# A change to a kernel

A Trainium2 kernel in raw Bass. Each change is traced through the code before it is run; then its result is given, and at the end why.

## The inputs

From the reference program:

~~~python
D_MODEL = 1024
BATCH = 1
SEQ = 512
DEPTH = 1
MEM_LEN = 256
EPS = 1e-6
SSD_INNER = 2 * D_MODEL
SSD_HEAD_DIM = 64
SSD_HEADS = SSD_INNER // SSD_HEAD_DIM
SSD_GROUPS = 4
SSD_HPG = SSD_HEADS // SSD_GROUPS
SSD_STATE = 128
SSD_CONV = 5
SSD_CHUNK = 128
SSD_XBC = SSD_INNER + 2 * SSD_GROUPS * SSD_STATE
ATTN_HEAD_DIM = 64
ATTN_Q_HEADS = D_MODEL // ATTN_HEAD_DIM
ATTN_KV_HEADS = 4
ATTN_GQA = ATTN_Q_HEADS // ATTN_KV_HEADS
ATTN_WIDTH = ATTN_Q_HEADS * ATTN_HEAD_DIM
ATTN_KV_WIDTH = ATTN_KV_HEADS * ATTN_HEAD_DIM
ATTN_WINDOW = 128
ATTN_BLOCK = 128
ROPE_THETA = 10000.0
XATTN_HEADS = 4
XATTN_HEAD_DIM = D_MODEL // XATTN_HEADS
FFN_HIDDEN = ((8 * D_MODEL + 3 * 256 - 1) // (3 * 256)) * 256
IN_SPLITS = (SSD_INNER, SSD_XBC, SSD_HEADS, SSD_HEADS, ATTN_WIDTH, ATTN_KV_WIDTH, ATTN_KV_WIDTH, 2 * D_MODEL)
IN_WIDTH = SSD_INNER + SSD_XBC + 2 * SSD_HEADS + ATTN_WIDTH + 2 * ATTN_KV_WIDTH + 2 * D_MODEL
D_MIX = D_MODEL
HGRN_W = D_MIX // 2
HGRN_HEADS = 4
def setup_inputs(seed=0):
    out = dict(first_inputs(seed))
    for name, value in second_inputs(seed + 1).items():
        if name != "x":
            out[name + "_2"] = value
    return out
def setup_inputs(seed=0):
    import zlib
    import numpy as np
    out = dict(_drawn_inputs(seed))
    spreads = {}
    factors = {'ssd_norm_g': 4.028,
     'attn_sink': 8.0,
     'norm_xattn_g': 8.0,
     'norm_mem_g': 8.0,
     'norm_ffn_g': 2.973,
     'ffn1_norm_2': 5.291,
     'mix_norm_2': 2.78,
     'lb_param_2': 8.0,
     'hgrn_out_norm_2': 8.0,
     'xattn_norm_2': 8.0,
     'mem_norm_2': 8.0,
     'ffn2_norm_2': 22.592,
     'final_norm_2': 8.077}
    for name, (base, spread) in spreads.items():
        noise = np.random.default_rng([zlib.crc32(name.encode()), seed]).standard_normal(out[name].shape)
        drawn = base * np.exp(spread * noise) if base else spread * noise
        out[name] = __import__('jax').numpy.asarray(drawn.astype(out[name].dtype))
    for name, factor in factors.items():
        out[name] = (out[name] * factor).astype(out[name].dtype)
    return out
~~~

## The kernel

This version passes the check below. Parts that the changes do not touch are left out, as marked.

~~~python
from contextlib import ExitStack
import concourse.bass as bass
from concourse import mybir
F32 = mybir.dt.float32
F32R = mybir.dt.float32r
I32 = mybir.dt.int32
ACT = mybir.ActivationFunctionType
ALU = mybir.AluOpType
AX = mybir.AxisListType
P = 128
S = 512
BASE = 17408
# ... lines 13 to 25 left out
    def up(self, engine, name, events, by):
        if name not in self.sems:
            self.sems[name] = self.make("s_" + name)
        self.count[name] = self.count.get(name, 0) + by
        for event in events:
            self.when[event] = (self.sems[name], self.count[name])
        if by == 1:
            self.latest[engine] = (self.sems[name], self.count[name])
        return self.sems[name], by
    def at(self, *event):
        if event not in self.when:
            assert not self.full, event
            return NONE
        return self.when[event]
# ... lines 40 to 46 left out
    def wait_ge(self, sem, n):
        if n and self.seen.get(id(sem), 0) < n:
            self.seen[id(sem)] = n
            self.engine.wait_ge(sem, n)
# ... lines 51 to 68 left out
def build(nc, io, scr):
    with ExitStack() as ctx:
# ... lines 71 to 74 left out
        T = Counts(lambda name: ctx.enter_context(nc.semaphore(name)))
        at = T.at
# ... lines 77 to 86 left out
        xT = at_kb(56, [P, 8, S], name="xT")
# ... lines 88 to 166 left out
        tmp = Ring([at_kb(104 + i * 2, [P, S], name="T") for i in range(4)])
# ... lines 168 to 181 left out
        def chunk(c):
            return slice(c * P, (c + 1) * P)
# ... lines 184 to 189 left out
        def columns(w, i, c0=0):
            return [(io[w], c0 + 512 * i, 512)]
        weights("k", [(io["w_in"], 6208, 256)], 8, "mix")
        weights("q0", columns("w_in", 0, 5184), 8, "mix")
        weights("v", [(io["w_in"], 6464, 256)], 8, "mix", nat=True)
# ... lines 195 to 199 left out
        weights("dt", [(io["w_in"], 5120, P)], 8, "mix")
        for n, c0 in (("ga", 7744), ("gs", 6720)):
            for i in range(2):
                weights(f"{n}{i}", columns("w_in", i, c0), 8, "mix")
        for i in range(2):
            weights(f"ba{i}", columns("w_branch_attn", i), 8, "o")
        for i in range(4):
            weights(f"z{i}", columns("w_in", i), 8, "mix", nat=True)
        for i in range(4):
            weights(f"mkv1{i}", columns("w_xattn_kv", i), 8, "m1", nat=i >= 2, ntok=256)
        for i in range(4):
            weights(f"mkv2{i}", columns("w_kv_mem_2", i), 8, "m2", nat=i >= 2, ntok=256)
        for i in range(2):
            weights(f"bs{i}", columns("w_branch_ssd", i), 16, "y")
        for i in range(2):
            weights(f"mo{i}", columns("w_mix_out", i), 8, "g")
        for i in range(2):
            weights(f"xq1{i}", columns("w_xattn_q", i), 8, "xat")
        for i in range(2):
            weights(f"xo1{i}", columns("w_xattn_out", i), 8, "xo1", order=(4, 6, 0, 2) if i else None)
        def ffn_weights(tag, g, gc, u, uc, down):
            for i in range(11):
                weights(f"{tag}{i}", [(io[g], gc + 256 * i, 256), (io[u], uc + 256 * i, 256)], 8, tag)
            for i in range(2):
                weights(f"{tag}d{i}", columns(down, i), 22, "h" + tag)
        ffn_weights("fa", "w_ffn_in", 0, "w_ffn_in", 2816, "w_ffn_out")
        ffn_weights("fb", "ffn1_gate_2", 0, "ffn1_up_2", 0, "ffn1_down_2")
        for n, i in (("hf", 1), ("hq", 0), ("hi", 2), ("hg", 3), ("hc", 5), ("hu", 6), ("hb", 4)):
            weights(n, columns("w_in_2", i), 8, "mix2", nat=n == "hi")
        for i in range(2):
            weights(f"ho{i}", columns("w_out_2", i), 8, "w2", order=(0, 4, 6, 2))
        for i in range(2):
            weights(f"xq2{i}", columns("w_q_mem_2", i), 8, "xat2")
        for i in range(2):
            weights(f"xo2{i}", columns("w_o_mem_2", i), 8, "xo2", order=(4, 6, 0, 2) if i else None)
        ffn_weights("fc", "ffn2_gate_2", 0, "ffn2_up_2", 0, "ffn2_down_2")
        NS = len(slots)
        X8h, X8l = [xh[:, k, :] for k in range(8)], [xl[:, k, :] for k in range(8)]
        OPERAND = {n: (X8h, X8l) for n in ("mix", "xat", "fa", "fb", "mix2", "xat2", "fc")}
        OPERAND["o"] = [oh[:, k, :] for k in range(8)], [ol[:, k, :] for k in range(8)]
        for i in (1, 2):
            OPERAND[f"m{i}"] = [mh[i][:, k, :] for k in range(8)], [ml[i][:, k, :] for k in range(8)]
        OPERAND["y"] = [y[:] for y in yh], [y[:] for y in yl]
        OPERAND["g"] = [gh[:, k, :] for k in range(8)], [gl[:, k, :] for k in range(8)]
        OPERAND["xo1"] = OPERAND["xo2"] = [x[:] for x in xoh], [x[:] for x in xol]
        OPERAND["hfa"] = OPERAND["hfb"] = OPERAND["hfc"] = [h[:] for h in hh], [h[:] for h in hl]
        OPERAND["w2"] = [w[:] for w in wh], [w[:] for w in wl]
# ... lines 247 to 253 stand in the diff
        def step(kind, *args):
            if kind == "mark":
                pay()
            ORDER.append((kind, args))
        def pay():
            while owed:
                owed.pop(0)()
        def load_to(j):
            while loaded[0] < min(j, NS):
                step("load", loaded[0])
                loaded[0] += 1
        def split_to(j):
            while ready[0] < min(j, NS):
                load_to(ready[0] + NR)
                step("w_hi", ready[0])
                if ready[0] < 4:
                    step("w_lo", ready[0])
                else:
                    soon(1, "w_lo", ready[0])
                ready[0] += 1
        def pump():
            old, aged[:] = list(aged), []
            if jobs:
                old.append(jobs.pop(0))
            for f in old:
                more = f()
                if callable(more):
                    aged.append(more)
            for what in tails:
                step(*what)
            tails.clear()
        def flush():
            pay()
            while jobs or aged:
                settle()
                pump()
            settle()
        def soon(points, *what):
            delayed.append([points, what])
        def point():
            due = [d for d in delayed if d[0] == 0]
            delayed[:] = [[d[0] - 1, d[1]] for d in delayed if d[0]]
            for d in sorted(due, key=lambda d: d[1][0] != "w_lo"):
                if callable(d[1][0]):
                    d[1][0](*d[1][1:])
                else:
                    step(*d[1])
# ... lines 301 to 354 left out
        def later(points, what):
            late.append(lambda: soon(points, what))
        def residual(tag, base):
            def evict(m):
# ... lines 359 to 364 left out
                if tag == "fin" and k in ON_POOL:
# ... lines 366 to 709 left out
            drain(scan)
            step("mark", "ssd")
            mean()
            beside.append([turn_y(0, 4), 2.0, 0.0])
        scan = start(ssd(), 3.6)
        for g in range(4):
            if g == 3:
                start(prepare(1, 4), 4)
            gemm(f"z{g}", ev_z(g))
        pace[0] = 0.5
        scan[1] = 1.9
        memory(1)
        memory(2)
        pace[0] = 1.0
        step("mark", "mem")
        start(turn_y(4, 16), 4)
        def ev_late():
            while posts:
                yield
            for _ in range(4):
                yield
            step("mark", "post")
            step("gs_load")
        start(ev_late(), 4)
        def ev_bs(base):
            def evict(m):
                tmp.new("bs", base + m)
                step("bs_out", base + m)
                soon(1, "bs_lo", base + m)
            return evict
        gemm("bs0", ev_bs(0))
        gemm("bs1", ev_bs(4))
        step("mark", "bs")
        gemm("mo0", residual("xat", 0))
        gemm("mo1", residual("xat", 4))
        def cross(tag, out):
            later(1, norm("xat" if tag == 1 else "xat2", wide=False))
            step("mark", f"cross{tag}")
            step("kv_load", tag)
            for i in range(8):
                soon(5 + i, "kv_split", tag, i)
                soon(6 + i, "kv_lo", tag, i)
            def heads(hs):
                for h in hs:
                    for half in range(2):
                        side.new("xs", tag, h, half)
                        step("x_scores", tag, h, half)
# ... lines 757 to 763 stand in the diff
                        step("x_turn" if what[0] == "t" else "x_pv", tag, h, i)
                    if what == "t2":
                        step("x_scale", tag, 3)
                    yield
            def ev_xq(base):
                def evict(m):
                    step("xq_out", tag, base + m)
                return evict
            gemm(f"xq{tag}0", ev_xq(0))
            first = start(heads((0, 1)), 2)
            gemm(f"xq{tag}1", ev_xq(4))
            drain(first)
            pay()
            second = start(heads((2, 3)), 4)
            for _ in range(2):
                next(second[0])
                point()
            step("mark", f"heads{tag}")
            gemm(f"xo{tag}0", residual(out, 0))
            gemm(f"xo{tag}1", residual(out, 4))
        def ffn(tag, out):
            if tag == "fb":
                def first():
                    side.new("rms", "fb")
                    side.new("rms", "fb2")
                    step("two_rms")
                    def both():
                        side.new("spread", "fb2")
                        step("mark", "Rfb2")
                        step("spread", "fb2")
                        def scale():
                            side.new("spread", "fb")
                            step("mark", "Rfb")
                            step("spread", "fb")
                            for k in range(8):
                                soon(1 + 2 * k, "x_scaled", k)
                        soon(3, scale)
                    soon(3, both)
                later(2, first)
            else:
                later(1, norm(tag))
            step("mark", f"{tag}")
            for i in range(11):
                def evict(m, i=i):
                    if m < 2:
                        tmp.new("gate", tag, 2 * i + m)
                        step("ffn_gate", tag, 2 * i + m)
# ... lines 811 to 837 left out
        def ev_silu(kind):
            def evict(m):
                step("h_out", kind, m)
                def job():
                    tmp.new("hs", kind, m)
# ... lines 843 to 906 left out
                yield
        gemm("hf", ev_f)
        gemm("hq", ev_silu("q"))
        rec = start(recur(), 1.75)
        gemm("hi", lambda m: step("i_out", m))
        gemm("hg", ev_silu("g"))
        gemm("hc", lambda m: step("c_out", m))
        gemm("hu", ev_u)
        gemm("hb", ev_b)
        step("mark", "rec")
        gemm("ho0", residual("xat2", 0), last=rec)
        settle()
        gemm("ho1", residual("xat2", 4))
        cross(2, "fc")
        ffn("fc", "fin")
        def tile_done(m, half):
            k = 4 + m
            step("half_sum", k, half)
            if half == 0:
                tmp.new("sq", "fin", k)
            step("half_square", k, half)
        ids = G["fcd1"]["ids"]
        for j, i in enumerate(ids):
            split_to(i + 3)
            for m in range(4) if i != ids[-1] else ():
                if j == 0:
                    main.new("fcd1", m)
                step("mm", "fcd1", j, m)
                pay()
                run_beside(0.25)
        settle()
        for half, banks in ((0, (0, 1, 2)), (1, (3, 0, 2))):
            for what, bank_ in zip(("rms", "last", "fin"), banks):
                main.new(what, "half", half, among=(bank_,))
        for m in range(4):
            side.new("later half", m)
        for half in range(2):
            for m in range(4):
                step("mm_half", m, half)
                pay()
                owed.append(lambda m=m, half=half: tile_done(m, half))
                if half == 1 and m == 1:
                    step("half_mean", 0)
                if half == 1 and m == 2:
                    step("half_inverse", 0)
        step("half_spread", 0)
        pay()
# ... lines 954 to 969 stand in the diff
        RNS = {tag: (Rn1, 1.0 / 1024) for tag in ("xat", "fa", "fb", "xat2", "fc", "fin")}
        RNS.update({"mix": (Rn, 1.0 / 1024), "mix2": (Rn, 1.0 / 1024), "m1": (Rmn, 1.0 / 1024), "m2": (Rmn, 1.0 / 1024),
                    "h": (small[:, 20:24], 1.0 / 128)})
        RES = {"mix": (None, None, "mix"), "xat": ("bs", None, "xat"), "fa": ("heads1", None, "ffn"),
               "fb": ("fad", None, "both"), "mix2": ("fbd", 0.5, "mix_2"), "xat2": ("rec", None, "xat_2"),
               "fc": ("heads2", None, "ffn2_2"), "fin": ("fcd", 0.5, None)}
        SUM_OF = {"xat": "mo", "fa": "xo1", "fb": "fad", "mix2": "fbd", "xat2": "ho", "fc": "xo2", "fin": "fcd"}
        BEFORE = {"xat": "x again", "fa": "xat", "fb": "fa", "mix2": "fb", "xat2": "mix2", "fc": "xat2", "fin": "fc"}
        SILU = {"q": (hq_, 0.5 * 128 ** -0.5), "g": (sg, 0.5)}
        LEVEL = (64, 32, 16, 8, 4, 2, 1)
        ENGINES = ("pe", "act", "dve", "pool")
        def conv_buffer(j):
            if j < 16:
                return stg[(j // 4) % 2][:, j % 4, :]
            return BT[:, j - 16, :] if j < 20 else CT[:, j - 20, :]
        def tensor(e, w):
            def up(name, *events):
                return T.up("pe", name, events, 1)
            def mm(out, l, r, start, stop, skip=False):
                return e.matmul(out, l, r, start=start, stop=stop, skip_group_check=skip)
            def weight_tile(name, j, m):
                g = G[name]
                i, n = g["ids"][j], g["n"]
                u, b = main(name, m)
                h, l = whi[i % NH], wlo[i % NH]
                xh_, xl_ = OPERAND[g["X"]]
                out = b[:, 0:n] if g["nat"] else b[:, 0:g["ntok"]]
                last = i == g["ids"][-1] or (name == "fcd1" and i == g["ids"][-2])
                w.wait_ge(*at("w lo", i))
                if j == 0:
                    w.wait_ge(*free(main, "main", u))
                for kk in range(2):
                    k = slots[i][1] + kk
                    first = j == 0 and kk == 0
                    w.wait_ge(*at("x lo", g["X"], k))
                    if g["nat"]:
                        a, c = xh_[k][:, chunk(m)], xl_[k][:, chunk(m)]
                        mm(out, a, h[:, kk, 0:n], first, False)
                        mm(out, a, l[:, kk, 0:n], False, False)
                        ins = mm(out, c, h[:, kk, 0:n], False, last and kk == 1)
                    else:
                        a, c = h[:, kk, chunk(m)], l[:, kk, chunk(m)]
                        mm(out, a, xh_[k], first, False)
                        mm(out, a, xl_[k], False, False)
                        ins = mm(out, c, xh_[k], False, last and kk == 1)
                if last and m == g["M"] - 1:
                    ins.then_inc(*up("gemm", ("full", name, m), ("w used", i)))
# ... lines 1017 to 1034 left out
            def half_tile(m, half):
# ... lines 1036 to 1039 left out
                cols = slice(256 * half, 256 * half + 256)
# ... lines 1041 to 1045 left out
                for kk in range(2):
# ... lines 1047 to 1049 left out
                    mm(out, a, xh_[k][:, cols], half == 1 and kk == 0, False, skip=half == 0)
                    mm(out, a, xl_[k][:, cols], False, False, skip=half == 0)
                    ins = mm(out, c, xh_[k][:, cols], False, kk == 1, skip=half == 0)
# ... lines 1053 to 1064 left out
            def half_spread(half):
                for what in ("last", "fin"):
                    u, b = main(what, "half", half)
                    w.wait_ge(*free(main, "main", u))
                    w.wait_ge(*at("half rn", half))
                    across_partitions(b, Rn1[:, 2 * half:2 * half + 2], 256).then_inc(*up("spread", ("half spread", what, half)))
# ... lines 1071 to 1083 left out
            def scores(i, pair):
                kv, n = ITEMS[i]
                k0, k1 = keys(i)
                for r in (2 * pair, 2 * pair + 1):
# ... lines 1088 to 1092 left out
                    w.wait_ge(*at("k there", kv))
# ... lines 1094 to 1124 left out
            def dt_turn():
# ... lines 1126 to 1128 left out
                w.wait_ge(*at("dt there"))
# ... lines 1130 to 1255 left out
            def select(h, li):
# ... lines 1257 to 1261 left out
                for c in range(4):
# ... lines 1263 to 1265 left out
                    for o in (0, 64):
                        cols = slice(c * P + o, c * P + o + 64)
                        ins = mm(b[o:o + 64, cols], t[:, cols], t[:, cols], True, True)
# ... lines 1269 to 1305 left out
            for kind, args in ORDER:
                if kind == "mark":
                    T.mark("pe", args[0])
                elif kind in does:
                    does[kind](*args)
        def scalar(e, w):
            def up(name, *events):
                return T.up("act", name, events, 1)
# ... lines 1314 to 1317 left out
            def x_in(k):
                if k in BY_ACT_IN:
                    e.dma_start(xT[:, k, :], io["xT"][chunk(k), :]).then_inc(*T.up("act", f"d_x_early{k}", [("x in", k)], 16))
# ... lines 1321 to 1333 left out
            def x_split(tag, k):
# ... lines 1335 to 1348 left out
                copy(xh[:, k, :], xT[:, k, :], g).then_inc(*up("x_hi", ("x hi", tag, k)))
            def square(tag, k):
                n, t = tmp("sq", tag, k)
                src, wide, gain = xT[:, k, :], S, 1.0
# ... lines 1353 to 1452 left out
            def dt_out():
# ... lines 1454 to 1457 left out
                copy(t[0:64, :], b[0:64, :]).then_inc(*up("dt_there", ("dt there",), ("main", "free", u)))
# ... lines 1459 to 1477 left out
            def cum():
# ... lines 1479 to 1484 left out
                for n, rows in (("cumF", slice(0, 32)), ("cumB", slice(32, 64))):
# ... lines 1486 to 1568 left out
            def kv_split(tag, i):
# ... lines 1570 to 1572 left out
                w.wait_ge(*at("xk there" if i < 4 else "xv there", tag))
# ... lines 1574 to 1630 left out
            def h_silu(kind, m):
                n, t = tmp("hs", kind, m)
                dst, c = SILU[kind]
                w.wait_ge(*free(tmp, "tmp", n))
                w.wait_ge(*at("h out", kind, m))
                e.activation(t[:], dst[:, m, :], ACT.Tanh, scale=0.5 / c).then_inc(*up("mixer2_act", ("h tanh", kind, m)))
            def i_out(m):
                u, b = main("hi", m)
                for other in ("pe", "dve", "pool"):
                    w.wait_ge(*at(other, "mixer2"))
                w.wait_ge(*at("rn", "mix2"))
                w.wait_ge(*at("full", "hi", m))
                copy(vi[:, m, :], b[:], Rn[:, m:m + 1]).then_inc(*up("v_in", ("v in", m), ("main", "free", u)))
            def u_first(m):
                n, t = tmp("u", m)
                w.wait_ge(*at("u out", m))
                copy(cu[:, m, :], t[:], V("cw2", 3 * m + 2)).then_inc(*up("u_first", ("u conv", m, 0)))
            def b_split(m):
                n, t = tmp("b", m)
                w.wait_ge(*at("b conv", m))
                copy(wh[4 + m][:], t[:]).then_inc(*up("branch_hi", ("w2 hi", 4 + m)))
            def level(h, li):
                n, t = W(h, li)
                w.wait_ge(*at("level in", h, li))
                e.activation(t[:], t[:], ACT.Exp).then_inc(*up("level_exp", ("level exp", h, li)))
            def ends(h):
                last = v4(bb[:, h, :])
                w.wait_ge(*at("ke in", h))
                e.activation(ke[:], ke[:], ACT.Exp).then_inc(*up("head_act", ("ke exp", h)))
                if h:
                    w.wait_ge(*at("h read", h - 1))
                    w.wait_ge(*at("h state", h - 1, 3))
                e.activation(qb_[:], bb[:, h, :], ACT.Exp).then_inc(*up("head_act", ("qb exp", h)))
                e.activation(dec[:], last[:, :, 127], ACT.Exp).then_inc(*up("head_act", ("dec", h)))
            def ke_turn(h):
                u, b = side("ke", h)
                w.wait_ge(*at("ke turn", h))
                if h:
                    w.wait_ge(*at("h states", h - 1))
                copy(kN[:, 0:384], b[:, 0:384]).then_inc(*up("head_act", ("kN", h), ("side", "free", u)))
            def h_read(h):
                u, b = side("ho", h)
                w.wait_ge(*at("h read", h))
                if h:
                    w.wait_ge(*at("h normed", h - 1))
                copy(acc[:], b[:]).then_inc(*up("head_act", ("h o", h), ("side", "free", u)))
                w.wait_ge(*at("h o", h))
                if h:
                    w.wait_ge(*at("w2 lo", h - 1))
                e.activation(osq[:], acc[:], ACT.Square).then_inc(*up("head_act", ("h sq", h)))
            def h_gate(h):
                w.wait_ge(*at("selected", h, 6))
# ... lines 1683 to 1692 stand in the diff
                if half == 0:
                    w.wait_ge(*free(tmp, "tmp", n))
                w.wait_ge(*at("half res", k, half))
                e.activation(t[:, cols], xT[:, k, cols], ACT.Square).then_inc(*up("square", ("half square", k, half)))
            def half_mean(half):
                rn = Rn1[:, 2 * half:2 * half + 2]
                w.wait_ge(*at("half mean", half))
                e.activation(rn, rn, ACT.Sqrt).then_inc(*up("rms_sqrt", ("half sqrt", half)))
            def half_R(half):
                u, b = main("fin", "half", half)
                w.wait_ge(*at("dve", "fcd"))
                w.wait_ge(*at("pool", "fcd"))
                w.wait_ge(*at("half spread", "fin", half))
                copy(R[:, 256 * half:256 * half + 256], b[:, 0:256]).then_inc(*up("R", ("half R", half), ("main", "free", u)))
            def fin_gain(k):
                w.wait_ge(*at("res", "fin", k))
                copy(xT[:, k, :], xT[:, k, :], V("fin_2", k)).then_inc(*up("fin_gain", ("fin gain", k)))
            does = {"gains_here": gains, "x_in": x_in, "sinks": sinks, "w_hi": weight, "x_split": x_split, "square": square, "rms": rms, "half_square": half_square, "half_mean": half_mean, "half_R": half_R,
                    "two_rms": two_rms, "spread": spread, "q_out": q_out, "k_out": k_out, "v_out": v_out,
                    "rotate": rotate, "p_exp": p_exp, "p_norm": p_norm,
                    "pt_out": pt_out, "o_out": o_out, "conv_first": conv_first, "silu": silu, "turned": turned, "dt_out": dt_out, "gate_tanh": gate_tanh,
                    "o_split": o_split, "dt": dt, "cum": cum, "difference": difference, "cb": cb, "state": state_, "decay": decay, "z_out": z_out,
                    "z_square": z_square, "y_mean": y_mean, "y_turn": y_turn, "bs_out": bs_out, "m_split": m_split,
                    "mv_out": mv_out, "kv_split": kv_split, "xq_out": xq_out, "x_scores": x_scores, "x_turn": x_turn, "x_pv": x_pv, "ffn_gate": ffn_gate,
                    "ffn_up": ffn_up, "bounds": bounds, "f_sig": f_sig, "f_log": f_log, "h_silu": h_silu,
                    "i_out": i_out, "u_first": u_first, "b_split": b_split, "level": level, "ends": ends, "ke_turn": ke_turn,
                    "h_read": h_read, "h_rms": lambda h: rms("h", h), "h_gate": h_gate, "fin_gain": fin_gain, "out": out}
            for kind, args in ORDER:
                if kind == "mark":
                    T.mark("act", args[0])
                elif kind in does:
                    does[kind](*args)
        def vector(e, w):
            def up(name, *events):
                return T.up("dve", name, events, 1)
            def tt(out, a, b, op):
                return e.tensor_tensor(out, a, b, op)
            def ts(out, a, s1, s2, op0, op1=None):
                if op1 is None:
                    return e.tensor_scalar(out, a, s1, None, op0)
                return e.tensor_scalar(out, a, s1, s2, op0, op1)
            def stt(out, a, s, b, op0, op1):
                return e.scalar_tensor_tensor(out, a, s, b, op0, op1)
            def sinks():
                w.wait_ge(*at("vec"))
                tt(gboth[:], V("fin", 0, 8), V("ffn1_2", 0, 8), ALU.mult).then_inc(*up("bounds", ("gboth",)))
                w.wait_ge(*at("rn", "mix"))
# ... lines 1740 to 1746 left out
            def x_lo(tag, k):
# ... lines 1748 to 1750 left out
                stt(xl[:, k, :], xT[:, k, :], g, xh[:, k, :].bitcast(F32), ALU.mult, ALU.subtract).then_inc(
# ... lines 1752 to 1774 left out
            def half_sum(k, half):
                w.wait_ge(*at("half", k - 4, half))
                if half == 0:
                    u, b = main("fcd1", k - 4)
                    w.wait_ge(*at("res", "fc", k))
                    stt(xT[:, k, :], b[:], 0.5, xT[:, k, :], ALU.mult, ALU.add).then_inc(
                        *up("res", ("half res", k, 0), ("main", "free", u)))
                else:
                    u, b = side("later half", k - 4)
                    x = xT[:, k, 256:512]
# ... lines 1785 to 1825 left out
            def score_max(i, pair):
# ... lines 1827 to 1831 left out
                for j in range(4):
                    w.wait_ge(*at("k there", j))
# ... lines 1834 to 1946 left out
            def cum():
# ... lines 1948 to 1956 left out
                for n, rows, low in (("cumF", slice(0, 32), slice(64, 96)), ("cumB", slice(32, 64), slice(96, 128))):
# ... lines 1958 to 2008 left out
            def y_add(p):
                g, o = p // 4, P * (p % 4)
                u, b = side("y", p)
                y, cols = v4(b[:]), slice(o, o + P)
                x = xg[g][:, :, cols]
# ... lines 2014 to 2016 left out
                if g % 2 == 0:
                    ins = tt(x, y, even[:, :, cols], ALU.add)
                else:
                    tt(x[:, 0:2, :], y[:, 0:2, :], odd[0][:, :, cols], ALU.add)
                    ins = tt(x[:, 2:4, :], y[:, 2:4, :], odd[1][:, :, cols], ALU.add)
                ins.then_inc(*up("scan_y", ("y in", p), ("side", "free", u)))
            def across_(g, c, d):
# ... lines 2024 to 2031 left out
                hs = slice(32 * d + 8 * g, 32 * d + 8 * g + 8)
                tt(v8(yt[d][:]), v8(b[:]), b64(ea[:, c, hs]), ALU.mult).then_inc(
# ... lines 2034 to 2110 left out
            def x_scores(tag, h, half):
                u, b = side("xs", tag, h, half)
                s = xs_[h % 2]
                two = slice(2 * half, 2 * half + 2)
# ... lines 2115 to 2161 left out
            def x_scaled(k):
                w.wait_ge(*at("R", "fb"))
                stt(xT[:, k, :], xT[:, k, :], V("fin", k), R2[:], ALU.mult, ALU.mult).then_inc(
                    *up("x_scaled", ("x scaled", k)))
            def residual(tag, k):
# ... lines 2167 to 2169 left out
                x = xT[:, k, :]
# ... lines 2171 to 2223 left out
            def h_silu(kind, m):
                n, t = tmp("hs", kind, m)
# ... lines 2226 to 2275 left out
            def level(h, li):
                L = LEVEL[li]
# ... lines 2278 to 2281 left out
                t0, t1 = halves(t[:], L)
                w.wait_ge(*free(W, "W", n))
                w.wait_ge(*at("f scan", h))
                tt(t1, b1, ref, ALU.subtract)
                tt(t0, ref, b0, ALU.subtract).then_inc(*up("level_dve", ("level in", h, li)))
            def level_mul(h, li):
                L = LEVEL[li]
                n, t = W(h, li)
                t1 = halves(t[:], L)[1]
                w.wait_ge(*at("h silu", "q", h))
                w.wait_ge(*at("level exp", h, li))
                tt(t1, t1, halves(hq_[:, h, :], L)[1], ALU.mult).then_inc(*up("level_dve", ("level q", h, li)))
# ... lines 2294 to 2341 left out
            def half_out(k, half):
                if k in ON_POOL:
                    return
                u, b = main("last", "half", half)
                x = xT[:, k, 256 * half:256 * half + 256]
# ... lines 2347 to 2366 left out
            for kind, args in ORDER:
                if kind == "mark":
                    T.mark("dve", args[0])
                elif kind in does:
                    does[kind](*args)
        def gpsimd(e, w):
            def up(name, *events):
                return T.up("pool", name, events, 1)
# ... lines 2375 to 2397 left out
            def weigh(g, i):
# ... lines 2399 to 2409 left out
                hs = slice(32 * d + 8 * g, 32 * d + 8 * g + 8)
                tt(v8(xw[i % 2][:]), v8(xg[g][:, c, :]), b64(wx[:, c, hs]), ALU.mult).then_inc(*up("scan_pool", ("weigh", g, i)))
# ... lines 2412 to 2424 left out
            def state_(g, i):
# ... lines 2426 to 2434 left out
                hs = slice(32 * d + 8 * g, 32 * d + 8 * g + 8)
                tt(v8(H[to][:]), v8(H[c][:]), b64(eto[:, c, hs]), ALU.mult).then_inc(*up("scan_pool", ("h decay", g, i)))
# ... lines 2437 to 2455 left out
            def level_mul(h, li):
                L = LEVEL[li]
                n, t = W(h, li)
                t0 = t[:].rearrange("p (n x) -> p n x", x=2 * L)[:, :, 0:L]
# ... lines 2460 to 2462 left out
                tt(t0, t0, k0, ALU.mult).then_inc(*up("level_k", ("level k", h, li)))
# ... lines 2464 to 2474 left out
            def half_square(k, half):
# ... lines 2476 to 2478 left out
                cols = slice(256 * half, 256 * half + 256)
# ... lines 2480 to 2484 left out
                tt(acc[:, cols], acc[:, cols], t[:, cols], ALU.add).then_inc(*up("sum_pool", ("half added", k, half)))
            def half_out(k, half):
                if k not in ON_POOL:
                    return
                cols = slice(256 * half, 256 * half + 256)
                w.wait_ge(*at("half R", half))
                w.wait_ge(*at("fin gain", k))
                tt(xT[:, k, cols], xT[:, k, cols], R[:, cols], ALU.mult).then_inc(*up("out_pool", ("half out", k, half)))
# ... lines 2493 to 2495 left out
            for kind, args in ORDER:
                if kind == "mark":
                    T.mark("pool", args[0])
                elif kind in does:
                    does[kind](*args)
        def sync(e, w):
            def up(name, *events):
                return T.up("sp", "d_" + name, events, 16)
            def gains():
                e.dma_start(vec[:, 0:8], io["vecs"][:, 0:8]).then_inc(*up("gains", ("gains",)))
            def vectors():
                e.dma_start(vec[:, 8:NVEC], io["vecs"][:, 8:NVEC]).then_inc(*up("vec", ("vec",)))
            def load(i):
# ... lines 2509 to 2513 left out
                for src, c0, n in pieces:
                    there = [("load", i)] if (src, c0, n) == pieces[-1] else []
                    e.dma_start(raw[i % NR][:, :, o:o + n], src[k * P:(k + 2) * P, c0:c0 + n].rearrange(
                        "(a p) n -> p a n", p=P)).then_inc(*up(f"load{i % NR}", *there))
                    o += n
            def x_in(k):
                if k in BY_ACT_IN:
                    return
                e.dma_start(xT[:, k, :], io["xT"][chunk(k), :]).then_inc(*up(f"x{k}", ("x in", k)))
            def constants():
                e.dma_start(cst[:], io["cst"].rearrange("p (a b) -> p a b", a=4)).then_inc(*up("cst", ("cst",)))
                e.dma_start(amask[:], io["amask"]).then_inc(*up("amask", ("amask in",)))
            def tables():
                e.dma_start(cos[:], io["cos"]).then_inc(*up("cos", ("cos in",)))
                e.dma_start(sin[:], io["sin"]).then_inc(*up("sin", ("sin in",)))
            def k_copy(m):
                w.wait_ge(*at("rotated", 8 + m))
                for j in range(2):
                    for half in range(2):
                        there = [("k there", 2 * m + j)] if half else []
                        e.dma_start(kdup[64 * half:64 * half + 64, 2 * m + j, :], kr[64 * j:64 * j + 64, m, :]).then_inc(
                            *up(f"k{2 * m + j}", *there))
            def gate_out(key, k):
                n, t = tmp(key, k)
                w.wait_ge(*at("gate out", key, k))
                e.dma_start(scr[key][chunk(k), :], t[:]).then_inc(
                    *up(f"t{n[0]}", ("gate there", key, k), ("tmp", "free", n)))
            def ga_load(k):
                w.wait_ge(*at("gate there", "ga", k))
                w.wait_ge(*at("x lo", "o", k) if k < 4 else at("ba out", k - 4))
                e.dma_start(gat[:, k % 4, :], scr["ga"][chunk(k), :]).then_inc(*up(f"gat{k}", ("gat in", k)))
            def ba_out(k):
                n, t = tmp("mix", k)
                w.wait_ge(*at("ba out", k))
                e.dma_start(scr["mix"][chunk(k), :], t[:]).then_inc(*up(f"t{n[0]}", ("mix there", k), ("tmp", "free", n)))
            def z_silu(g, m):
                n, t = tmp("z", g, m)
                w.wait_ge(*at("z silu", g, m))
                e.dma_start(scr["z"][chunk(m), 512 * g:512 * g + 512], t[:]).then_inc(
                    *up(f"t{n[0]}", ("z there", g, m), ("tmp", "free", n)))
            def z_load(g, c):
                n, z = zb(g, c)
                for other in ("pe", "act", "dve"):
                    w.wait_ge(*at(other, "ba"))
                w.wait_ge(*free(zb, "zb", n))
                w.wait_ge(*at("z there", g, c))
                e.dma_start(z[:], scr["z"][chunk(c), 512 * g:512 * g + 512]).then_inc(*up(f"zb{n[0]}", ("z in", g, c)))
            def x_again():
                w.wait_ge(*at("y turn", 15))
                for k in range(8):
                    e.dma_start(xT[:, k, :], io["xT"][chunk(k), :]).then_inc(*up(f"x{k}", ("x again", k)))
            def gs_load():
                for other in ENGINES:
                    w.wait_ge(*at(other, "post"))
                for k in range(8):
                    w.wait_ge(*at("gate there", "gs", k))
                    e.dma_start(gs[:, k, :], scr["gs"][chunk(k), :]).then_inc(*up(f"gat{k}", ("gs in", k)))
                for k in range(8):
                    w.wait_ge(*at("mix there", k))
                    e.dma_start(mx[:, k, :], scr["mix"][chunk(k), :]).then_inc(*up(f"mx{k}", ("mx in", k)))
            def m_load(tag, k):
                w.wait_ge(*at("w used", G["z3"]["ids"][k // 4 if tag == 1 else 3]))
                src = io["memT" if tag == 1 else "memT_2"]
                e.dma_start(mt[tag][:, k, :], src[chunk(k), :]).then_inc(*up(f"mx{k}", ("m in", f"m{tag}", k)))
            def mk_out(tag, i, m):
                n, t = tmp("mk_out", tag, i, m)
                w.wait_ge(*at("mk out", tag, i, m))
                e.dma_start(scr[f"k{tag}"][chunk(4 * i + m), :], t[:, 0:256]).then_inc(
                    *up(f"t{n[0]}", ("mk there", tag, 4 * i + m), ("tmp", "free", n)))
            def mv_out(tag, i, m):
                n, t = tmp("mv_out", tag, i, m)
                w.wait_ge(*at("mv out", tag, i, m))
                e.dma_start(scr[f"v{tag}"][chunk(m), 512 * i:512 * i + 512], t[:]).then_inc(
                    *up(f"t{n[0]}", ("mv there", tag, i, m), ("tmp", "free", n)))
            def kv_load(tag):
                for other in ENGINES:
                    w.wait_ge(*at(other, f"cross{tag}"))
                for k in range(8):
                    w.wait_ge(*at("mk there", tag, k))
                e.dma_start(xk[:], scr[f"k{tag}"].rearrange("(a p) n -> p a n", p=P)).then_inc(*up("xk", ("xk there", tag)))
                for i in range(2):
                    for m in range(2):
                        w.wait_ge(*at("mv there", tag, i, m))
                e.dma_start(xv[:], scr[f"v{tag}"].rearrange("(a p) n -> p a n", p=P)).then_inc(*up("xv", ("xv there", tag)))
            def bounds():
# ... lines 2599 to 2609 stand in the diff
                    "m_load": m_load, "mk_out": mk_out, "mv_out": mv_out, "kv_load": kv_load, "bounds": bounds,
                    "out": out}
            for kind, args in ORDER:
# ... lines 2613 to 2619 stand in the diff
                for d in range(2):
                    if (d, c) not in ((0, 0), (1, 3)):
                        LAST_OFF[g, c, d] = seen.get(d)
                        seen[d] = (g, c)
        for program in (sync, scalar, vector, gpsimd, tensor):
            program(StandIn(), Waits(StandIn()))
        T.again()
        block = ctx.enter_context(nc.Block())
        @block.sync
        def _(e):
            sync(e, Waits(e))
        @block.scalar
        def _(e):
            scalar(e, Waits(e))
        @block.vector
        def _(e):
            vector(e, Waits(e))
        @block.gpsimd
        def _(e):
            gpsimd(e, Waits(e))
        @block.tensor
        def _(e):
            tensor(e, Waits(e))
VECS = [("mix", "norm_mix_g"), ("xat", "norm_xattn_g"), ("mem", "norm_mem_g"), ("ffn", "norm_ffn_g"),
        ("fin", "norm_final_g"), ("ffn1_2", "ffn1_norm_2"), ("mix_2", "mix_norm_2"), ("xat_2", "xattn_norm_2"),
        ("mem_2", "mem_norm_2"), ("ffn2_2", "ffn2_norm_2"), ("fin_2", "final_norm_2"), ("hn", "hgrn_out_norm_2"),
        ("gssd", "ssd_norm_g")]
WEIGHTS = ["w_in", "w_branch_attn", "w_branch_ssd", "w_mix_out", "w_xattn_q", "w_xattn_kv", "w_xattn_out", "w_ffn_in",
           "w_ffn_out", "ffn1_gate_2", "ffn1_up_2", "ffn1_down_2", "w_in_2", "w_out_2", "w_q_mem_2", "w_kv_mem_2",
           "w_o_mem_2", "ffn2_gate_2", "ffn2_up_2", "ffn2_down_2"]
def constants():
    import numpy as np
    i = np.arange(P)
    ident = (i[:, None] == i[None, :])
    le = i[:, None] <= i[None, :]
    cst = np.concatenate([ident, np.ones((P, P)), le, le.T], axis=1).astype(np.float32)
    big = np.float32(-1e30)
    z = np.zeros((P, P), np.float32)
    prev = np.where(i[None, :] >= i[:, None], 0, big)
    nxt = np.where(i[None, :] <= i[:, None], 0, big)
    amask = np.concatenate([prev, z, nxt], axis=1).astype(np.float32)
    smask = np.concatenate([np.where(le, 0, big), np.where(le.T, 0, big)], axis=1).astype(np.float32)
    lv = []
    for L in (64, 32, 16, 8, 4, 2, 1):
        same = (i[:, None] // (2 * L)) == (i[None, :] // (2 * L))
        left = (i % (2 * L)) < L
        lv.append(same & left[:, None] & ~left[None, :])
# ... lines 2667 to 2673 left out
def kernel(**inputs):
# ... lines 2675 to 2679 left out
    def put(name, cols):
        vecs[:, VEC[name]:VEC[name] + cols.shape[1]] = cols
    for name, key in VECS:
        put(name, a[key].reshape(-1, P).T)
    put("cw", a["conv_w"][0].T.reshape(24, P, 5).transpose(1, 0, 2).reshape(P, 120))
    put("cb", a["conv_b"][0].reshape(24, P).T)
    put("cw2", a["conv_w_2"][0].reshape(4, P, 3).transpose(1, 0, 2).reshape(P, 12))
    put("lb", np.concatenate([a["lb_param_2"][r].reshape(4, P).T for r in range(2)], axis=1))
# ... lines 2688 to 2691 left out
    arrays = {"vecs": vecs, "xT": a["x"][0].T, "memT": a["mem"][0].T, "memT_2": a["mem_2"][0].T}
# ... lines 2693 to 2697 left out
    io = {k: nc.dram_tensor("in_" + k, v.shape, F32, kind="ExternalInput").ap() for k, v in arrays.items()}
    io["out"] = nc.dram_tensor("out_0", (1024, S), F32, kind="ExternalOutput").ap()
    scr = {k: nc.dram_tensor("scr_" + k, s, F32, kind="Internal").ap() for k, s in
           (("ga", (1024, S)), ("gs", (1024, S)), ("mix", (1024, S)), ("z", (S, 2048)), ("k1", (1024, 256)),
            ("v1", (256, 1024)), ("k2", (1024, 256)), ("v2", (256, 1024)))}
    build(nc, io, scr)
    r = run_bass_kernel_spmd(nc, [{"in_" + k: v for k, v in arrays.items()}], core_ids=[0])
    return np.ascontiguousarray(r.results[0]["out_0"].T).reshape(1, S, 1024)
~~~

## The check

Each version is built for the chip and then run in the instruction-level simulator with its race detector on. The run must end, and the outputs must be finite and agree with the reference within bounds. A version can fail by a data race, a semaphore race, a deadlock, NaN or inf, wrong values, a read of memory that it has not written, or a refusal by the build. The simulator fills memory that was never written with NaN and refuses most reads of bytes that still belong to an earlier tile.

## Change 1, to the kernel above

~~~diff
--- before.py
+++ after.py
@@ -247,7 +247,7 @@
         def turn_of(i):
             return (i + 2) % 10
         ORDER = []
-        ON_POOL, BY_ACT, BY_ACT_IN = (0, 3), (2, 5, 6, 3), (0, 1, 3, 5)
+        ON_POOL, BY_ACT, BY_ACT_IN, OUT_BY = (0, 3), (2, 5, 6, 3), (0, 1, 3, 5), (0, 1, 2, 6, 4, 7, 6, 7)
         loaded, ready = [0], [0]
         clock, pace = [0.0], [0.75]
         jobs, aged, beside, late, delayed, tails, owed = [], [], [], [], [], [], []
@@ -757,7 +757,7 @@
                     yield
                     if h != 3:
                         step("x_scale", tag, h)
-                for what in ("t0", "t1", "v0", "", "v1") if hs[0] == 0 else ("t2", "", "v2", "t3", "", "v3"):
+                for what in ("t0", "t1", "v0", "", "v1") if hs[0] == 0 else ("t2", "", "", "", "v2", "t3", "", "v3"):
                     for i in range(2 if what else 0):
                         h = int(what[1])
                         side.new("xt" if what[0] == "t" else "xo", tag, h, i)
@@ -954,16 +954,19 @@
         step("half_R", 0)
         for k in (1, 2, 4, 0, 3):
             step("half_out", k, 0)
+            step("out", k, 0)
         step("half_mean", 1)
         step("half_out", 5, 0)
+        step("out", 5, 0)
         step("half_inverse", 1)
         step("half_spread", 1)
         step("half_R", 1)
         for k in (6, 7):
             step("half_out", k, 0)
+            step("out", k, 0)
         for k in (1, 2, 4, 5, 0, 6, 7, 3):
             step("half_out", k, 1)
-            step("out", k)
+            step("out", k, 1)
         assert ready[0] == NS and not (jobs or aged or beside or delayed or owed)
         SUMS = {tag: (acc, S) for tag in ("mix", "xat", "fa", "fb", "mix2", "xat2", "fc", "fin")}
         SUMS.update({"fb2": (R, S), "m1": (macc, 256), "m2": (macc, 256), "h": (osq, S)})
@@ -1683,10 +1686,11 @@
                 w.wait_ge(*at("h read", h))
                 w.wait_ge(*at("h gated", h))
                 copy(wh[h][:], osq[:]).then_inc(*up("branch_hi", ("w2 hi", h)))
-            def out(k):
-                if k in BY_ACT:
+            def out(k, half):
+                if half and k in BY_ACT:
                     w.wait_ge(*at("half out", k, 1))
-                    e.dma_start(io["out"][chunk(k), :], xT[:, k, :]).then_inc(*T.up("act", f"d_out{k}", [("out there", k)], 16))
+                    e.dma_start(io["out"][chunk(k), 256:512], xT[:, k, 256:512]).then_inc(
+                        *T.up("act", f"d_out{k}", [("out there", k, 1)], 16))
             def half_square(k, half):
                 n, t = tmp("sq", "fin", k)
                 cols = slice(256 * half, 256 * half + 256)
@@ -2599,11 +2603,13 @@
                 for other in ENGINES:
                     w.wait_ge(*at(other, "mixer2"))
                 e.dma_start(lvl[:], io["lvl"].rearrange("p (a b) -> p a b", a=7)).then_inc(*up("lvl", ("lvl in",)))
-            def out(k):
-                if k in BY_ACT:
+            def out(k, half):
+                if half and k in BY_ACT:
                     return
-                w.wait_ge(*at("half out", k, 1))
-                e.dma_start(io["out"][chunk(k), :], xT[:, k, :]).then_inc(*up(f"x{k}", ("out there", k)))
+                cols = slice(256 * half, 256 * half + 256)
+                w.wait_ge(*at("half out", k, half))
+                e.dma_start(io["out"][chunk(k), cols], xT[:, k, cols]).then_inc(
+                    *up(f"x{OUT_BY[k]}", ("out there", k, half)))
             does = {"gains": gains, "vec": vectors, "load": load, "x_in": x_in, "constants": constants, "tables": tables,
                     "k_copy": k_copy, "gate_out": gate_out, "ga_load": ga_load, "ba_out": ba_out,
                     "z_silu": z_silu, "z_load": z_load, "x_again": x_again, "gs_load": gs_load,
@@ -2613,7 +2619,8 @@
                 if kind in does:
                     does[kind](*args)
             for k in range(8):
-                w.wait_ge(*at("out there", k))
+                for half in range(2):
+                    w.wait_ge(*at("out there", k, half))
         LAST_OFF, seen = {}, {}
         for g in range(4):
             for c in range(4):
~~~

### Trace

1. The hunks, in order.
- `OUT_BY = (0, 1, 2, 6, 4, 7, 6, 7)`: maps an output row block to a semaphore `d_x0`..`d_x7`.
- `heads((2, 3))`: two more blank turns between `t2` and `v2`. This touches the emission order of `x_pv`, `side` and the `xo` gemm.
- Tail: eight new `step("out", k, 0)`. The old `out` becomes `step("out", k, 1)`.
- ACT `out`: only half 1 of k in (2, 5, 6, 3), columns 256:512, semaphore `d_out{k}`.
- SP `out`: half 0 of every k and half 1 of 0, 1, 4, 7, semaphore `d_x{OUT_BY[k]}`.
- SP tail: sixteen waits in place of eight.

2. Two blank turns: can the xo gemm be emitted ahead of the `x_pv` it needs? `yield` stands once per h after the score loop. The two `next(second[0])` calls cover scores 2, then `x_scale` 2 and scores 3. Later resumes were t2, blank, v2, t3, blank, v3, so v2 was resume 3 and v3 resume 6. They are now t2, three blanks, v2 (5), t3 (6), blank, v3 (8).

3. `gemm("xo{tag}0")` has natural order: slots k=0, 2, 4, 6, four m each. k=4 starts at mm 9 and k=6 at mm 13. The tail spends `run_beside(0.25)` per mm, and `start(..., 4)` at that rate would give one resume per mm. Then v2 comes at 5, before 9, and v3 at 8, before 13. The bodies of `start` and `run_beside` are left out, so this is arithmetic on the visible rates, not proof. A late v2 would make the tensor engine wait for its own later instruction. On these numbers it does not.

4. `side.new` order: xt 2, xo 2, xt 3, xo 3 is unchanged relative to each other. `x_scale` 3 still follows t2. That closes.

5. Are the bytes that `out(k, 0)` reads final? It reads `xT[:, k, 0:256]` after `at("half out", k, half)` with half 0. Pool publishes `("half out", k, half)` after writing `xT[:, k, cols]`. The Vector form takes `256 * half` columns, but its increment is among left-out lines; the old code already waited on the event with its last index 1. For k in (0, 3), `fin_gain` writes the full row, and Pool's half 0 waits `fin gain`. The later `half_out(k, 1)` writes 256:512 only. The DMA's read and that write are disjoint columns, so no data race is found.

6. Does half 1 on ACT depend on half 0? It reads and writes only columns 256:512. The SP copy writes `io["out"][chunk(k), 0:256]`. The DRAM destinations are disjoint and every pair (k, half) is issued once: 8 + 4 on SP, 4 on ACT, 16 in all. The run per partition is 1 KiB, and the 128-partition leading dimension is intact. Both DMAs are plain HWDGE copies between SBUF and DRAM, which is legal.

7. Can SP stall? The new waits follow the order of `half_out` steps: 1, 2, 4, 0, 3, then 5, then 6, 7, then half 1. Nothing visible in the tail waits on an SP event that comes later. No cycle is found.

8. Semaphore values on `d_x{k}`. `x_in` adds 16 on SP only for k not in (0, 1, 3, 5); `x_again` adds 16 for all k. Before the outputs, `d_x0` and `d_x1` stand at 16, and `d_x2`, `d_x4`, `d_x6`, `d_x7` at 32. `x_again` increments are consumed long before (`BEFORE` names "x again" for the first residual), so they cannot mix with the outputs.

9. Output increments:
- `d_x0`: (0,0) to 32, (0,1) to 48.
- `d_x1`: (1,0) to 32, (1,1) to 48.
- `d_x2`: (2,0) to 48.
- `d_x4`: (4,0) to 48, (4,1) to 64.
- `d_x6`: (3,0) to 48, (6,0) to 64.
- `d_x7`: (5,0) to 48, (7,0) to 64, (7,1) to 80.
Before the change each of these semaphores had a single output DMA.

10. Is one DMA finished before the next with the same semaphore is issued? SP `out` waits only for `half out`, a compute event. Nothing waits on `("out there", 3, 0)` before `out(6, 0)`, nor on `("out there", 0, 0)` before `out(0, 1)`. All twelve SP DMAs are issued, then the final loop starts. So (3,0) and (6,0) may be in flight together, as may (5,0), (7,0) and (7,1).

11. Does issue order on SP order their increments? The Trainium skill's page on DMA says completion is not FIFO per issuing engine, and that two DMAs in flight sharing a semaphore let a wait for the first be filled by completions of the second; it asks for one semaphore per in-flight slot.

12. Is an intermediate value actually waited for? The loop is `for k in range(8): for half in range(2): w.wait_ge(*at("out there", k, half))`. At k=0, half 0, `seen` holds nothing at or above 32 for `d_x0` on SP, so a real `wait_ge(d_x0, 32)` is emitted with both (0,0) and (0,1) outstanding. At k=3 comes `wait_ge(d_x6, 48)`, below its total of 64. At k=5 comes `wait_ge(d_x7, 48)`, below its total of 80. `Waits` drops only a lower or equal value, and these ascend, so none is dropped.

13. Could the later waits excuse it? The final totals 48, 64 and 80 are waited too, so the data in DRAM is complete at the end. The values would be right. The intermediate wait on `d_x0` at 32 is still satisfiable by different increments, which is what a semaphore race is.

14. Do the unchanged lines show the same pattern? `k_copy` puts two DMAs on one semaphore but publishes an event only for the second, so only the total is waited. `load` does the same with `pieces[-1]`. `x_again`, `gs_load` and `constants` use a separate semaphore for every DMA, and reuse comes after other waits. `m_load` shares `mx{k}` between memories, and its placement is left out. The printed code thus mostly avoids waiting on an intermediate value with a later DMA outstanding.

15. Weighing. Data movement, shapes and the last waits are sound, and the head reordering fits its gemm on visible rates. The fault met first is the wait for `("out there", 0, 0)` on `d_x0` at 32, while `out(0, 1)` may supply part of the count. It depends on whether the detector treats one SP queue's DMAs as ordered, which the cited page denies. The forecast is a semaphore race. A deadlock from the delayed `x_pv` is a distant second.

Verdict before the run: it fails with a semaphore race (chance of passing: 35 in 100).

### Result

The version failed with a semaphore race.

~~~text
SemaphoreRace: SP (I-1985) waits for semaphore $140 s_d_x0 >= 32, which can be met by SP (I-1960) (incremented it to 32) and also by SP (I-1974) (incremented it to 48): on hardware the wait may pass after either.
~~~

## Trying a fix

Step 12 found it: `s_d_x0 >= 32` (I-1985) is the wait for `("out there", 0, 0)`; I-1960 and I-1974 are the two halves. The repair must wait only for totals. Descending k, half 1 first, meets each total first; `seen` drops the lower counts, on `d_x1`, `d_x4`, `d_x6`, `d_x7` too.

~~~diff
--- before.py
+++ after.py
@@ -2619,6 +2619,6 @@
                 if kind in does:
                     does[kind](*args)
-            for k in range(8):
-                for half in range(2):
+            for k in reversed(range(8)):
+                for half in (1, 0):
                     w.wait_ge(*at("out there", k, half))
         LAST_OFF, seen = {}, {}
~~~

The emitted waits on shared semaphores become `d_x7` 80, `d_x6` 64, `d_x4` 64, `d_x2` 48, `d_x1` 48 and `d_x0` 48, each needing every increment; the four `d_out` waits stay. No DMA moves, so no new cycle arises. The remaining risk is an older wait on `d_x6` or `d_x7` that the reuse by other blocks could disturb, or a fault hidden in the later `x_pv`. Both look unlikely. Chance of passing: 91 in 100.

The patched version passed the check.

The run confirms that waiting for totals ends the race and that the blank turns and half-row copies pass with it; the patched version was not run on a chip. The patch removes the wait that could be met in two ways and gives up no overlap: all sixteen copies stay and nothing is issued later. The failing loop already waited for the same totals, so the patch quiets the check and adds no guarantee about the output. "The repair must wait only for totals" is too strong: a semaphore for each copy in flight, chosen where `OUT_BY` is used, would also do.

## Why change 1 failed

A wait that counts a DMA still in flight is safe from another DMA's increment that it did not count only when that increment is ordered after the wait, or after the increments that the wait counted. `out(0, 1)` is neither. The Trainium skill's page on DMA gives the reason: completion is not FIFO per issuing engine. Before the change each semaphore had at most one output DMA, so no wait in the tail stood below a total.

On a chip no harm follows from these lines: the failing loop also waits for the same totals, and nothing between reads the output (not run on a chip).

The trace in hindsight. The forecast was right. Steps 8 and 10 to 12, with the counts listed in step 9, decided it.

Step 9 is false in "each of these semaphores had a single output DMA". Before the change `d_x0`, `d_x1`, `d_x4` and `d_x7` had one each, while `d_x2` and `d_x6` had none, since 2 and 6 are in `BY_ACT` and went out on `d_out{k}`.

Step 3 was a guess: `run_beside(0.25)` is printed only in the `fcd1` loop, and the body of `gemm` is left out. The patched version keeps the added blank turns, so the deadlock named as distant second does not occur. Step 15's doubt about one SP queue is settled: the checker does not take the increments of these two DMAs as ordered.

To carry over. When a change puts several DMAs on the same semaphore, list the running totals and look for any wait on a total below the last while a later DMA may be in flight, ordered neither after that wait nor after the increments it counts. Wait for the final total only, give each DMA its own semaphore, or issue the later DMA after the wait.
